# A change to a kernel

A Trainium2 kernel in raw Bass. Each change is traced through the code before it is run; then its result is given, and at the end why.

## The inputs

From the reference program:

~~~python
D_MODEL = 1024
BATCH = 1
SEQ = 512
DEPTH = 2
DEC_BATCH = 8
DEC_SEQ = 16
PAST_LEN = 256
CHUNK = 64
N_HEADS = 8
HEAD_DIM = 64
ATT_W = N_HEADS * HEAD_DIM
IDX_HEADS = 4
IDX_DIM = 64
TOPK_MAX = 256
CONV_W = 512
CONV_K = 3
D_FF = 2816
Q_BLOCK = 64
ROPE_THETA = 10000.0
EPS = 1e-6
NEG = -1e30
IDX_SCALE = (IDX_DIM ** -0.5) * (IDX_HEADS ** -0.5)
IN_SIZES = (ATT_W, ATT_W, ATT_W, IDX_HEADS * IDX_DIM, IDX_DIM, IDX_HEADS, CONV_W, CONV_W, CONV_W, 2 * D_MODEL)
W_IN_COLS = sum(IN_SIZES)
kernel_name = 'dsa_shortconv_macaron_stream_step'
_drawn_inputs = setup_inputs
def setup_inputs(seed: int = 0) -> dict:
    key = jax.random.key(seed)
    ks = jax.random.split(key, 20)
    f = jnp.float32
    def w(k, shape, fan_in):
        return jax.random.normal(k, shape, f) * (fan_in ** -0.5)
    def gain(k, shape):
        return 1.0 + 0.01 * jax.random.normal(k, shape, f)
    return {
        'x_prompt': jax.random.normal(ks[0], (BATCH, SEQ, D_MODEL), f),
        'x_sample': jax.random.normal(ks[1], (DEC_BATCH, DEC_SEQ, D_MODEL), f),
        'cache_k': jax.random.normal(ks[2], (DEPTH, DEC_BATCH, PAST_LEN, N_HEADS, HEAD_DIM), f),
        'cache_v': jax.random.normal(ks[3], (DEPTH, DEC_BATCH, PAST_LEN, N_HEADS, HEAD_DIM), f),
        'cache_kidx': jax.random.normal(ks[4], (DEPTH, DEC_BATCH, PAST_LEN, IDX_DIM), f),
        'state_conv': jax.random.normal(ks[5], (DEPTH, DEC_BATCH, CONV_K - 1, CONV_W), f),
        'ffn1_norm': gain(ks[6], (DEPTH, D_MODEL)),
        'ffn1_up': w(ks[7], (DEPTH, D_MODEL, 2 * D_FF), D_MODEL),
        'ffn1_down': w(ks[8], (DEPTH, D_FF, D_MODEL), D_FF),
        'mix_norm': gain(ks[9], (DEPTH, D_MODEL)),
        'w_in': w(ks[10], (DEPTH, D_MODEL, W_IN_COLS), D_MODEL),
        'conv_w': w(ks[11], (DEPTH, CONV_K, CONV_W), CONV_K),
        'w_branch': w(ks[12], (DEPTH, ATT_W + CONV_W, D_MODEL), ATT_W),
        'w_out': w(ks[13], (DEPTH, D_MODEL, D_MODEL), D_MODEL),
        'ffn2_norm': gain(ks[14], (DEPTH, D_MODEL)),
        'ffn2_up': w(ks[15], (DEPTH, D_MODEL, 2 * D_FF), D_MODEL),
        'ffn2_down': w(ks[16], (DEPTH, D_FF, D_MODEL), D_FF),
        'final_norm': gain(ks[17], (D_MODEL,)),
    }
def setup_inputs(seed=0):
    import zlib
    import numpy as np
    out = dict(_drawn_inputs(seed))
    spreads = {}
    factors = {'ffn1_norm': 4.025,
     'ffn2_norm': 51.784,
     'final_norm': 188.797,
     'mix_norm': 3.648,
     'cache_k': 3.185,
     'cache_v': 4.357}
    for name, (base, spread) in spreads.items():
        noise = np.random.default_rng([zlib.crc32(name.encode()), seed]).standard_normal(out[name].shape)
        drawn = base * np.exp(spread * noise) if base else spread * noise
        out[name] = __import__('jax').numpy.asarray(drawn.astype(out[name].dtype))
    for name, factor in factors.items():
        out[name] = (out[name] * factor).astype(out[name].dtype)
    return out
~~~

## The kernel

This version passes the check below. Parts that the changes do not touch are left out, as marked.

~~~python
from contextlib import ExitStack
import numpy as np
import concourse.bass as bass
from concourse import mybir
D_MODEL, SEQ, DEPTH, STREAMS, NEW, PAST = 1024, 512, 2, 8, 16, 256
HEADS, HD, ATT_W = 8, 64, 512
IDX_HEADS, CONV_W, D_FF = 4, 512, 2816
EPS = 1e-6
TOP_PROMPT = min(256, SEQ // 4)
TOP_STREAM = min(256, (PAST + NEW) // 4)
P = 128
T = SEQ + STREAMS * NEW
HALF = T // 2
KB = D_MODEL // P
TT = T // P
FB = D_FF // P
GROUPS = [8, 7, 7]
# ... lines 18 to 30 stand in the diff
NEG = -1e30
TAKEN = -3.0e38
MASK = -float(2 ** 100)
IDX_UNITS = [(t, h) for t in (3, 2, 1) for h in range(IDX_HEADS)] + [(4, h) for h in range(IDX_HEADS)]
IDX_COLS = {1: 2 * P, 2: 3 * P, 3: 4 * P, 4: PAST + P}
# ... lines 36 to 39 left out
for _b in range(STREAMS):
    ATT_UNITS.append(("stream", _b, 0))
    ATT_UNITS += [("prompt", (4 * _b + i) // HEADS, (4 * _b + i) % HEADS) for i in range(4)]
NU = len(ATT_UNITS)
GROUP_OF, _g = [], -1
for _kind, _, _h in ATT_UNITS:
    _g += 1 if _kind == "stream" or _h % 2 == 0 else 0
# ... lines 47 to 54 stand in the diff
    PIECES[_i * (NU + 1) // (LATE_CONV * KB)].append(divmod(_i, KB))
F = mybir.dt.float32
R = mybir.dt.float32r
B16 = mybir.dt.bfloat16
ALU = mybir.AluOpType
ACT = mybir.ActivationFunctionType
AX = mybir.AxisListType.X
def build(nc, wts, x_in, gains_in, cos_in, sin_in, ident_in, bmask_in, convw_in, state_in,
          kcache_in, vcache_in, kidx_in, y_out, k_out, v_out, ki_out, conv_out):
    ctx = ExitStack()
    with ctx:
        spot = [(nc.sbuf_base + 31) // 32 * 32]
        def at(name, shape, dt, offset):
            return nc.alloc_sbuf_tensor_at(name, shape, dt, offset=offset)
# ... lines 69 to 73 left out
        x, _ = new("x", [P, KB, T])
        h_hi, _ = new("h_hi", [P, KB, T], R)
        h_lo, _ = new("h_lo", [P, KB, T], R)
        g_hi, _ = new("g_hi", [P, KB, T], R)
        g_lo, _ = new("g_lo", [P, KB, T], R)
        w_raw, _ = new("w_raw", [P, 2, KB * P])
        w_hi, _ = new("w_hi", [P, 2, KB * P], R)
        w_lo, _ = new("w_lo", [P, 2, KB * P], R)
        m_hi, mix_at = new("m_hi", [P, KB, T], R)
        m_lo, _ = new("m_lo", [P, KB, T], R)
        part = 4 * T
        qT = at("qT", [P, AB, T], F, mix_at)
        kT = at("kT", [P, AB, T], F, mix_at + 4 * part)
        qiT = at("qiT", [P, 2, T], F, mix_at + 8 * part)
        kiT = at("kiT", [P, T], F, mix_at + 10 * part)
        v_sb = at("v_sb", [P, TT, ATT_W], F, mix_at + 11 * part)
        masks = at("masks", [P, 10 * P], B16, mix_at + 15 * part)
        cos_t, _ = new("cos_t", [P, T])
        sin_t, _ = new("sin_t", [P, T])
        r, _ = new("r", [P, T])
        sq, sq_at = new("sq", [P, T])
# ... lines 95 to 100 stand in the diff
        qi_diag = at("qi_diag", [P, 2, 4, P], F, cache_at + 12 * KB * P)
        assert 4 * 9 * P + 4 * SLOTS <= 8 * KB * P
        tmp, _ = new("tmp", [P, 3, T])
        prob, prob_at = new("prob", [P, 2, 4 * P])
        bmask_f = at("bmask_f", [P, P], F, prob_at)
        prob3 = at("prob3", [P, 4 * P], F, mix_at + 10 * part)
        pT = at("pT", [P, 2, 4 * P], F, mix_at + 8 * part)
        probs = [prob[:, 0, :], prob[:, 1, :], prob3[:, :]]
        s_mask, _ = new("s_mask", [P, IDX_COLS[4]], B16)
        bmask, _ = new("bmask", [P, P], B16)
        ident, _ = new("ident", [P, P])
        ident_b, _ = new("ident_b", [P, P], B16)
        spread, _ = new("spread", [P, 2, HEADS, NEW], B16)
        ones, _ = new("ones", [P, 1])
        gains, _ = new("gains", [P, (3 * DEPTH + 1) * KB])
        gain, _ = new("gain", [P, KB])
        convw, _ = new("convw", [P, CB, 3])
        state, _ = new("state", [P, CB, STREAMS, 2])
        tails, _ = new("tails", [P, CB, 2 + 2 * STREAMS])
        top8, _ = new("top8", [P, 4, 8])
        wi, _ = new("wi", [P, TT, IDX_HEADS])
        r_tok, _ = new("r_tok", [P, TT])
        neg_max, _ = new("neg_max", [P, 4])
        total, _ = new("total", [P, 4])
        inv, _ = new("inv", [P, 4])
        waited, _ = new("waited", [P, 1])
        lin = [ctx.enter_context(nc.psum_tensor(f"lin{i}", [P, 2, 512], F)) for i in range(2)]
# ... lines 128 to 133 stand in the diff
        def res(slot):
            return lin[slot][:, :, 0:HALF]
        def flat(slot):
            return lin[slot][:, :, :].rearrange("p a n -> p (a n)")
        class Signal:
            def __init__(self, name, per_layer, ahead=0):
                self.sem = ctx.enter_context(nc.semaphore(name))
                self.per_layer, self.ahead = per_layer, ahead
            def count(self, L, k):
                return L * self.per_layer + (k + self.ahead)
# ... lines 144 to 148 left out
        lo_ready = Signal("lo_ready", TILES)
        tile_done = Signal("tile_done", TILES)
        evacuated = Signal("evacuated", RESULTS, 2)
# ... lines 152 to 158 left out
        h_hi_done = Signal("h_hi_done", 3 * KB, KB)
        h_ready = Signal("h_ready", 3 * KB, KB)
        sum_done = Signal("sum_done", 3, 1)
        mean_done = Signal("mean_done", 3, 1)
# ... lines 163 to 173 stand in the diff
        idx_products = Signal("idx_products", 16)
        relu_done = Signal("relu_done", 16)
        idx_added = Signal("idx_added", 16)
        scores_ready = Signal("scores_ready", 1)
# ... lines 178 to 195 left out
        pv_done = Signal("pv_done", NU)
# ... lines 197 to 202 left out
        m_ready = Signal("m_ready", KB)
# ... lines 204 to 212 left out
        def _(sp):
            for s in range(2):
                sp.dma_start(w_raw[:, s, :], wts[s]).then_inc(raw_in[s], 16)
            with sp.Fori(0, ALL_TILES // 2) as i:
                for s in range(2):
                    sp.wait_ge(lo_ready.sem, 2 * i + (s + 1))
                    sp.dma_start(w_raw[:, s, :], wts[2 * i + (s + 2)]).then_inc(raw_in[s], 16)
        @block.gpsimd
        def _(pool):
            with pool.Fori(0, ALL_TILES // 2 + 1) as i:
                for s in range(2):
                    pool.wait_ge(hi_ready.sem, 2 * i + (s + 1))
                    nc.gpsimd.tensor_tensor(w_lo[:, s, :], w_raw[:, s, :], w_hi[:, s, :].bitcast(F),
                                            ALU.subtract).then_inc(lo_ready.sem, 1)
        @block.tensor
        def _(pe):
            def passes(out, s, c, rhs_hi, rhs_lo, first, last):
                whi, wlo = w_hi[:, s, c * P:(c + 1) * P], w_lo[:, s, c * P:(c + 1) * P]
                for n, (w, a) in enumerate(((whi, rhs_hi), (whi, rhs_lo), (wlo, rhs_hi))):
                    for half in range(2):
# ... lines 233 to 245 stand in the diff
                pe.wait_ge(evacuated.sem, evacuated.count(L, m - 1))
                pe.wait_ge(lo_ready.sem, lo_ready.count(L, n + 1))
                for c in range(KB):
                    if c == KB - 1:
                        sum_squares(L, p)
# ... lines 251 to 264 stand in the diff
                for half in range(2):
                    ins = nc.tensor.matmul(bank[:, 2 + half, 0:HALF], ones[:, 0:1].to_broadcast([P, P]),
                                           acc[:, half * HALF:(half + 1) * HALF], start=True, stop=True)
                ins.then_inc(sum_done.sem, 1)
# ... lines 269 to 288 left out
            def idx_unit(L, u):
                t, h = IDX_UNITS[u]
                out = bank[:, u % 4, :]
                lane = slice(64 * (h % 2), 64 * (h % 2) + 64)
                if u >= 4:
                    pe.wait_ge(relu_done.sem, relu_done.count(L, u - 3))
                if t < 4:
                    ins = nc.tensor.matmul(out[:, 0:IDX_COLS[t]], qiT[lane, h // 2, t * P:(t + 1) * P],
                                           kiT[lane, 0:IDX_COLS[t]], start=True, stop=True)
                else:
                    pe.wait_ge(qi_placed.sem, qi_placed.count(L, h + 1))
                    for pair in range(4):
                        nc.tensor.matmul(out[:, 0:PAST], qi_diag[:, h % 2, pair, :], ki_cache[:, pair, :],
                                         start=pair == 0, stop=pair == 3)
                    ins = nc.tensor.matmul(out[:, PAST:PAST + P], qiT[lane, h // 2, SEQ:T], kiT[lane, SEQ:T],
                                           start=True, stop=True)
                ins.then_inc(idx_products.sem, 1)
# ... lines 306 to 340 left out
            def weigh(L, u):
# ... lines 342 to 355 left out
                else:
                    lane = slice(64 * (h % 2), 64 * (h % 2) + 64)
                    for b in range(nb):
                        ins = nc.tensor.matmul(out[lane, 0:P], v_sb[:, b, h * HD:(h + 1) * HD],
                                               pT[:, u % 2, b * P:(b + 1) * P], start=b == 0, stop=b == nb - 1)
                ins.then_inc(pv_done.sem, 1)
            pe.wait_ge(ones_set, 1)
            with pe.Fori(0, DEPTH) as L:
# ... lines 364 to 401 stand in the diff
                pe.wait_ge(masks_ready.sem, masks_ready.count(L, 1))
                pe.wait_ge(evacuated.sem, evacuated.count(L, m))
                for step in range(NU + 3):
                    if step < NU:
                        logits(L, step)
                    for tile, c in PIECES[step]:
                        n, m = CONV_AT + EARLY_CONV + tile, CONV_RES + EARLY_CONV + tile
                        if c == 0:
                            pe.wait_ge(evacuated.sem, evacuated.count(L, m))
                            pe.wait_ge(lo_ready.sem, lo_ready.count(L, n + 1))
                        ins = passes(res(0), n % 2, c, h_hi[:, c, :], h_lo[:, c, :], c == 0, c == KB - 1)
                        if c == KB - 1:
                            ins.then_inc(tile_done.sem, 1)
# ... lines 415 to 418 left out
                with pe.Fori(0, KB // 2) as jj:
                    pe.wait_ge(o_kept.sem, o_kept.count(L, NG))
                    pe.wait_ge(evacuated.sem, evacuated.count(L, GATE_RES))
                    for j2 in range(2):
                        for s in range(2):
                            pe.wait_ge(evacuated.sem, evacuated.count(L, GATE_RES - 1 + 2 * j2 + s + 4 * jj))
                            ring = (3 * j2 + s) % 2
                            pe.wait_ge(lo_ready.sem, lo_ready.count(L, GATE_AT + 1 + 3 * j2 + s + 6 * jj))
                            for c in range(KB):
                                ins = passes(res(s), ring, c, h_hi[:, c, :], h_lo[:, c, :], c == 0, c == KB - 1)
                            ins.then_inc(tile_done.sem, 1)
                        ring = (3 * j2 + 2) % 2
                        pe.wait_ge(o_att_lo.sem, o_att_lo.count(L, AB))
                        pe.wait_ge(lo_ready.sem, lo_ready.count(L, GATE_AT + 3 + 3 * j2 + 6 * jj))
                        pe.wait_ge(mixed.sem, mixed.count(L, 3 * j2 + 6 * jj))
                        for part_ in range(2):
                            for c in range(AB):
                                b = part_ * AB + c
                                ins = passes(bank[:, 2 * part_:2 * part_ + 2, 0:HALF], ring, b,
# ... lines 438 to 446 stand in the diff
        def _(act):
            def split(L, k, i=0, step=2):
                s = k % 2
                act.wait_ge(tile_done.sem, L * TILES + (k - 1) + (step * i))
                act.wait_ge(raw_in[s], L * (8 * TILES) + 16 * (k // 2 + 1) + (8 * step) * i)
                nc.scalar.activation(w_hi[:, s, :], w_raw[:, s, :], ACT.Copy).then_inc(hi_ready.sem, 1)
# ... lines 453 to 457 left out
            def root(L, p):
                act.wait_ge(mean_done.sem, mean_done.count(L, p))
                nc.scalar.activation(tmp[:, 1, :], tmp[:, 0, :], ACT.Sqrt).then_inc(root_done.sem, 1)
            def closing(L, n0, m0, p):
                for j in range(KB):
                    split(L, n0 + j + 2)
                    def arrived():
                        if j:
                            act.wait_ge(acc_done.sem, acc_done.count(L, (p - 1) * KB + j))
                        act.wait_ge(evacuated.sem, evacuated.count(L, m0 + j + 1))
                    norm_block(j, arrived)
                root(L, p)
            def ffn(L, f, n0, m0):
                done = 0
                for g, nb in enumerate(GROUPS):
                    with act.Fori(0, nb) as i:
                        split(L, n0 + 2, i)
                        act.wait_ge(evacuated.sem, evacuated.count(L, m0 + 1 + 2 * i))
                        nc.scalar.activation(tmp[:, 1, :], tmp[:, 0, :], ACT.Silu).then_inc(silu_done.sem, 1)
                        split(L, n0 + 3, i)
                        act.wait_ge(evacuated.sem, evacuated.count(L, m0 + 2 + 2 * i))
                        nc.scalar.activation(g_hi[:, i, :], tmp[:, 2, :], ACT.Copy).then_inc(g_hi_done.sem, 1)
# ... lines 480 to 493 left out
            def place_qi(L, h):
                if h >= 2:
                    act.wait_ge(idx_products.sem, idx_products.count(L, 12 + h - 1))
                src = qiT[64 * (h % 2):64 * (h % 2) + 64, h // 2, SEQ:T].rearrange(
                    "p (pair par t) -> p pair par t", pair=4, par=2)
                for par in range(2):
                    dst = qi_diag[64 * par:64 * par + 64, h % 2, :, :].rearrange(
                        "p pair n -> p (pair n)")
                    dst = diagonal(dst, 16 * par, P + 2 * NEW, 4)
                    ins = nc.scalar.activation(dst, src[:, :, par, :], ACT.Copy)
                ins.then_inc(qi_placed.sem, 1)
            def load_cache(L, b):
                act.dma_start(caches[:, b % 2, 0, :], kcache_in[L, b]).then_inc(cache_in[b % 2].sem, 16)
                act.dma_start(caches[:, b % 2, 1, :], vcache_in[L, b]).then_inc(cache_in[b % 2].sem, 16)
            def place_q(L, b):
                if b >= 2:
                    act.wait_ge(logits_done.sem, logits_done.count(L, 5 * (b - 2) + 1))
                for par in range(2):
                    dst = q_diag[64 * par:64 * par + 64, b % 2, :, :].rearrange("p c n -> p (c n)")
                    dst = diagonal(dst, 16 * par, P + 2 * NEW, AB)
                    src = qT[64 * par:64 * par + 64, :, SEQ + NEW * b:SEQ + NEW * (b + 1)]
                    nc.scalar.activation(dst, src, ACT.Copy)
                nc.scalar.activation(spread[:, b % 2, :, :],
                                     ident_b[:, NEW * b:NEW * (b + 1)].unsqueeze(1).to_broadcast([P, HEADS, NEW]),
                                     ACT.Copy).then_inc(q_placed.sem, 1)
# ... lines 519 to 526 left out
            def take_turned(L, u):
                n = unit_columns(u)
                if u >= 2:
                    act.wait_ge(pv_done.sem, pv_done.count(L, u - 1))
                act.wait_ge(turned.sem, turned.count(L, u + 1))
                nc.scalar.activation(pT[:, u % 2, 0:n], turn_bank[:, 0:n], ACT.Copy).then_inc(pT_done.sem, 1)
# ... lines 533 to 535 left out
            for dst, src in ((ident[:, :], ident_in), (cos_t[:, :], cos_in), (sin_t[:, :], sin_in),
                             (bmask_f[:, :], bmask_in)):
                act.dma_start(dst, src).then_inc(consts_in, 16)
            for s in range(2):
                act.wait_ge(raw_in[s], 16)
                nc.scalar.activation(w_hi[:, s, :], w_raw[:, s, :], ACT.Copy).then_inc(hi_ready.sem, 1)
# ... lines 542 to 549 left out
            with act.Fori(0, DEPTH) as L:
                ffn(L, 0, FFN1_AT, 0)
                act.dma_start(convw[:, :, :], convw_in[L]).then_inc(layer_in.sem, 16)
                act.dma_start(state[:, :, :, :], state_in[L]).then_inc(layer_in.sem, 16)
                act.dma_start(ki_cache[:, :, :], kidx_in[L]).then_inc(layer_in.sem, 16)
                n = MIX_AT
                m = MIX_RES
                turns = 0
# ... lines 558 to 567 stand in the diff
                    ct, what = divmod(n - CONV_AT, 3)
                    if what == 1:
                        act.wait_ge(evacuated.sem, evacuated.count(L, m + 1))
                        nc.scalar.activation(tails[:, ct, 0:2], tmp[:, 1, SEQ - 2:SEQ], ACT.Copy)
                        nc.scalar.activation(
                            tails[:, ct, 2:].rearrange("p (b t) -> p b t", t=2),
                            tmp[:, 1, SEQ:T].rearrange("p (b t) -> p b t", t=NEW)[:, :, NEW - 2:NEW],
                            ACT.Copy).then_inc(tails_kept.sem, 1)
# ... lines 576 to 602 stand in the diff
                load_cache(L, 1)
                act.wait_ge(stored.sem, stored.count(L, 16))
                act.dma_start(k_out[L], kT[:, :, :]).then_inc(stored.sem, 16)
                act.dma_start(v_out[L], v_sb[:, :, :]).then_inc(stored.sem, 16)
                place_q(L, 0)
                for step in range(NU + 3):
                    if step < NU:
                        kind, b, _ = ATT_UNITS[step]
                        exps(L, step)
                        if kind == "stream" and b + 1 < STREAMS:
# ... lines 613 to 621 stand in the diff
                            conv_result(CONV_AT + EARLY_CONV + tile, CONV_RES + EARLY_CONV + tile)
                act.wait_ge(tails_kept.sem, tails_kept.count(L, CB))
                act.dma_start(conv_out[L], tails[:, :, :]).then_inc(tails_stored.sem, 16)
                act.wait_ge(o_kept.sem, o_kept.count(L, NG))
                for c in range(AB):
                    nc.scalar.activation(g_hi[:, c, :], qT[:, c, :], ACT.Copy).then_inc(o_att_hi.sem, 1)
                act.wait_ge(stored.sem, stored.count(L, 48))
                with act.Fori(0, KB // 2) as jj:
                    for j2 in range(2):
                        for s in range(2):
                            split(L, GATE_AT + 3 * j2 + s + 2, jj, 6)
                            act.wait_ge(evacuated.sem, evacuated.count(L, GATE_RES + 1 + 2 * j2 + s + 4 * jj))
                            nc.scalar.activation(tmp[:, s, :], tmp[:, s, :], ACT.Sigmoid).then_inc(gate_done.sem, 1)
                        split(L, GATE_AT + 3 * j2 + 4, jj, 6)
                        act.wait_ge(mixed.sem, mixed.count(L, 3 * j2 + 3 + 6 * jj))
                        nc.scalar.activation(m_hi[:, 2 * jj + j2, :], tmp[:, 2, :], ACT.Copy).then_inc(m_hi_done.sem, 1)
# ... lines 638 to 640 left out
            for j in range(KB):
                act.wait_ge(y_scaled, j + 1)
                act.dma_start(y_out[:, j * T:(j + 1) * T], x[:, j, :]).then_inc(y_stored, 16)
            act.wait_ge(y_stored, 16 * KB)
        @block.vector
        def _(dve):
            def leave(L, n, m, s, out, scaled_by, factor=None):
                dve.wait_ge(tile_done.sem, tile_done.count(L, n + 1))
# ... lines 649 to 653 left out
                ins.then_inc(evacuated.sem, 1)
# ... lines 655 to 689 left out
            def ffn(L, f, n0, m0):
                done = 0
                for g, nb in enumerate(GROUPS):
# ... lines 693 to 705 left out
                    if g < len(GROUPS) - 1:
                        with dve.Fori(0, KB // 2) as i:
                            for s in range(2):
                                dve.wait_ge(tile_done.sem, tile_done.count(L, n0 + s + 1 + 2 * i))
                                xb = x[:, 2 * i + s, :]
                                nc.vector.scalar_tensor_tensor(out=halves(xb), in0=res(s), scalar=0.5,
                                                               in1=halves(xb), op0=ALU.mult,
                                                               op1=ALU.add).then_inc(evacuated.sem, 1)
# ... lines 714 to 721 left out
            def add_head(L, u):
                t, h = IDX_UNITS[u]
                dve.wait_ge(relu_done.sem, relu_done.count(L, u + 1))
                part_ = prob[:, u % 2, 0:IDX_COLS[t]]
# ... lines 726 to 733 left out
            def choose_round(L, k):
                tiles = [t for t in (3, 2, 1, 4) if k < ROUNDS[t]]
                whole = {t: s_scores[:, :] if t == 4 else scores_of(t) for t in tiles}
                if k:
                    dve.wait_ge(top_taken.sem, top_taken.count(L, k))
                else:
                    dve.wait_ge(scores_ready.sem, scores_ready.count(L, 1))
                nc.vector.memset(waited[:, :], 0.0)
                for t in tiles:
                    ins = nc.vector.max(top8[:, t - 1, :], whole[t])
                ins.then_inc(top_found.sem, 1)
                dve.wait_ge(top_found.sem, top_found.count(L, k + 1))
                nc.vector.memset(waited[:, :], 0.0)
                for t in tiles:
                    ins = nc.vector.match_replace(whole[t], top8[:, t - 1, :], whole[t], TAKEN)
                ins.then_inc(top_taken.sem, 1)
            def masks_from_scores(L):
                dve.wait_ge(top_taken.sem, top_taken.count(L, NROUNDS))
                for t in (1, 2, 3):
                    at_ = t * (t + 1) * P // 2
                    nc.vector.tensor_scalar(masks[:, at_:at_ + IDX_COLS[t]], scores_of(t), -2e38, MASK,
                                            ALU.is_gt, ALU.mult)
                nc.vector.tensor_scalar(s_mask[:, :], scores_of(4), -2e38, MASK, ALU.is_gt,
                                        ALU.mult).then_inc(masks_ready.sem, 1)
                nc.vector.memset(q_diag[:, :, :, :], 0.0).then_inc(q_diag_cleared.sem, 1)
# ... lines 759 to 766 stand in the diff
            def convolve(L, ct):
                u, y = tmp[:, 1, :], tmp[:, 2, :]
                us = u[:, SEQ:T].rearrange("p (b t) -> p b t", t=NEW)
                ys = y[:, SEQ:T].rearrange("p (b t) -> p b t", t=NEW)
                w = [convw[:, ct, i:i + 1] for i in range(3)]
                st = state[:, ct, :, :]
                nc.vector.tensor_scalar(y, u, w[2], None, ALU.mult).then_inc(conv_step.sem, 1)
# ... lines 774 to 781 left out
                nc.vector.tensor_tensor(y, y, r[:, :], ALU.mult).then_inc(conv_step.sem, 1)
                dve.wait_ge(conv_step.sem, conv_step.count(L, 8 * ct + 8))
            def row_max(L, u):
                dve.wait_ge(logits_done.sem, logits_done.count(L, u + 1))
                nc.vector.tensor_reduce(out=neg_max[:, u % 3:u % 3 + 1], in_=logit_banks[u % 3][:, 0:unit_columns(u)],
                                        axis=AX, op=ALU.max, negate=True).then_inc(max_done.sem, 1)
            def normalise(L, u):
# ... lines 789 to 792 left out
                nc.vector.tensor_scalar(p_, p_, inv[:, u % 3:u % 3 + 1], None, ALU.mult).then_inc(prob_done.sem, 1)
            def keep_out(L, u):
                kind, a, h = ATT_UNITS[u]
                g = GROUP_OF[u]
                dve.wait_ge(pv_done.sem, pv_done.count(L, u + 1))
# ... lines 798 to 806 left out
            nc.vector.memset(ones[:, :], 1.0).then_inc(evacuated.sem, 1)
            nc.vector.memset(inv[:, :], 1.0).then_inc(evacuated.sem, 1)
            nc.vector.memset(neg_max[:, :], 0.0).then_inc(mixed.sem, 1)
            dve.wait_ge(evacuated.sem, 2)
# ... lines 811 to 819 left out
            nc.vector.tensor_copy(ident_b[:, :], ident[:, :]).then_inc(ident_in_place, 1)
            reciprocal_root(0, 0)
            with dve.Fori(0, DEPTH) as L:
# ... lines 823 to 825 left out
                nc.vector.memset(s_scores[:, PAST + P:SLOTS], -TAKEN).then_inc(diag_cleared.sem, 1)
                dve.wait_ge(diag_cleared.sem, diag_cleared.count(L, 1))
                nc.vector.memset(masks[0:64, 64:P], MASK)
                n, m = MIX_AT, MIX_RES
# ... lines 830 to 881 stand in the diff
                        if ct:
                            dve.wait_ge(o_conv_lo.sem, o_conv_lo.count(L, ct))
                        leave(L, n, m, s, tmp[:, 0, :], r[:, :])
                        dve.wait_ge(evacuated.sem, evacuated.count(L, m + 1))
                        nc.vector.tensor_tensor(tmp[:, 0, :], tmp[:, 0, :], r[:, :], ALU.mult).then_inc(cx_scaled.sem, 1)
                    elif what == 1:
                        if ct:
                            dve.wait_ge(tails_kept.sem, tails_kept.count(L, ct))
                        dve.wait_ge(tile_done.sem, tile_done.count(L, n + 1))
                        dve.wait_ge(cx_scaled.sem, cx_scaled.count(L, ct + 1))
                        nc.vector.tensor_tensor(halves(tmp[:, 1, :]), res(s), halves(tmp[:, 0, :]),
                                                ALU.mult).then_inc(evacuated.sem, 1)
                        dve.wait_ge(evacuated.sem, evacuated.count(L, m + 1))
                        convolve(L, ct)
                    else:
                        leave(L, n, m, s, tmp[:, 0, :], tmp[:, 2, :])
                        dve.wait_ge(o_conv_hi.sem, o_conv_hi.count(L, ct + 1))
# ... lines 899 to 905 stand in the diff
                        k += 1
                    if k == NROUNDS:
                        k += 1
                        masks_from_scores(L)
                for step in range(NU + 4):
                    if step < NU:
# ... lines 912 to 923 left out
                with dve.Fori(0, KB // 2) as jj:
                    for j2 in range(2):
# ... lines 926 to 928 left out
                        dve.wait_ge(tile_done.sem, tile_done.count(L, GATE_AT + 3 * j2 + 3 + 6 * jj))
                        nc.vector.tensor_tensor(halves(tmp[:, 0, :]), bank[:, 0:2, 0:HALF], halves(tmp[:, 0, :]),
                                                ALU.mult).then_inc(mixed.sem, 1)
                        nc.vector.tensor_tensor(halves(tmp[:, 1, :]), bank[:, 2:4, 0:HALF], halves(tmp[:, 1, :]),
                                                ALU.mult).then_inc(mixed.sem, 1)
                        dve.wait_ge(mixed.sem, mixed.count(L, 3 * j2 + 2 + 6 * jj))
                        nc.vector.tensor_tensor(tmp[:, 2, :], tmp[:, 0, :], tmp[:, 1, :], ALU.add).then_inc(mixed.sem, 1)
                        dve.wait_ge(m_hi_done.sem, m_hi_done.count(L, j2 + 1 + 2 * jj))
                        nc.vector.tensor_tensor(m_lo[:, 2 * jj + j2, :], tmp[:, 2, :],
                                                m_hi[:, 2 * jj + j2, :].bitcast(F), ALU.subtract).then_inc(m_ready.sem, 1)
# ... lines 939 to 941 left out
            for j in range(KB):
                nc.vector.scalar_tensor_tensor(out=x[:, j, :], in0=x[:, j, :], scalar=gain[:, j:j + 1], in1=r[:, :],
                                               op0=ALU.mult, op1=ALU.mult).then_inc(y_scaled, 1)
def unit_columns(u):
    kind, a, _ = ATT_UNITS[u]
# ... lines 947 to 949 left out
def kernel(x_prompt, x_sample, cache_k, cache_v, cache_kidx, state_conv, ffn1_norm, ffn1_up, ffn1_down,
# ... lines 951 to 959 left out
    def blocks(w):
# ... lines 961 to 963 left out
    def put(w):
        nonlocal n
        b = blocks(w)
        wts[n, :, :b.shape[1]] = b
        n += 1
    def put_ffn(up, down):
        f0 = 0
        for nb in GROUPS:
# ... lines 972 to 974 left out
            for j in range(KB):
                put(down[f0 * P:(f0 + nb) * P, j * P:(j + 1) * P])
            f0 += nb
    for L in range(DEPTH):
        put_ffn(a["ffn1_up"][L], a["ffn1_down"][L])
        sizes = (ATT_W, ATT_W, ATT_W, 256, 64, IDX_HEADS, CONV_W, CONV_W, CONV_W, D_MODEL, D_MODEL)
        q, k, v, qi, ki, w_idx, cb, cc, cx, ga, gb = np.split(a["w_in"][L], np.cumsum(sizes)[:-1], axis=1)
# ... lines 982 to 992 stand in the diff
            put(cols(cb, j))
        for j in range(KB):
            put(cols(ga, j))
            put(cols(gb, j))
            put(cols(a["w_branch"][L], j))
# ... lines 998 to 1003 left out
    for L in range(DEPTH):
        norms += [a["ffn1_norm"][L], a["mix_norm"][L], a["ffn2_norm"][L]]
    norms.append(a["final_norm"])
    half = HD // 2
# ... lines 1008 to 1036 left out
        args.append(nc.dram_tensor(name, v_.shape, F, kind="ExternalInput").ap())
    for name, shape in outs.items():
        args.append(nc.dram_tensor(name, shape, F, kind="ExternalOutput").ap())
# ... lines 1040 to 1052 left out
~~~

## The check

Each version is built for the chip and then run in the instruction-level simulator with its race detector on. The run must end, and the outputs must be finite and agree with the reference within bounds. A version can fail by a data race, a semaphore race, a deadlock, NaN or inf, wrong values, a read of memory that it has not written, or a refusal by the build. The simulator fills memory that was never written with NaN and refuses most reads of bytes that still belong to an earlier tile.

## Change 1, to the kernel above

~~~diff
--- before.py
+++ after.py
@@ -18,13 +18,15 @@
 AB = ATT_W // P
 CB = CONV_W // P
 FFN_TILES = 2 * FB + KB * len(GROUPS)
-PROJ = 2 + 1 + 1 + AB + AB + AB + 3 * CB
+Q_AT, K_AT, V_AT = 3, 3 + AB + 1, 3 + 2 * AB + 1
+PROJ = V_AT + KB // 2 + 3 * CB
+PROJ_RES = 3 + 2 * AB + 3 + 3 * CB
 MIX_TILES = PROJ + 3 * KB + KB
 FFN1_AT, MIX_AT, FFN2_AT = 0, FFN_TILES, FFN_TILES + MIX_TILES
 GATE_AT = MIX_AT + PROJ
 OUT_AT = GATE_AT + 3 * KB
 TILES = 2 * FFN_TILES + MIX_TILES
-MIX_RES, GATE_RES = FFN_TILES, FFN_TILES + PROJ
+MIX_RES, GATE_RES = FFN_TILES, FFN_TILES + PROJ_RES
 OUT_RES, FFN2_RES = GATE_RES + 2 * KB, GATE_RES + 3 * KB
 RESULTS = FFN2_RES + FFN_TILES
 ALL_TILES = DEPTH * TILES
@@ -47,8 +49,10 @@
     GROUP_OF.append(_g)
 LAST_OF = [u for u in range(NU) if u == NU - 1 or GROUP_OF[u + 1] != GROUP_OF[u]]
 NG = len(LAST_OF)
-CONV_AT, CONV_RES = MIX_AT + 4 + 3 * AB, MIX_RES + 4 + 3 * AB
+CONV_AT, CONV_RES = GATE_AT - 3 * CB, GATE_RES - 3 * CB
+assert TILES % 2 == RESULTS % 2 == MIX_AT % 2 == MIX_RES % 2 == CONV_AT % 2 == CONV_RES % 2 == 0
 EARLY_CONV = 6
+BEFORE_V = 6
 LATE_CONV = 3 * CB - EARLY_CONV
 PIECES = [[] for _ in range(NU + 3)]
 for _i in range(LATE_CONV * KB):
@@ -95,6 +99,7 @@
         acc, _ = new("acc", [P, T])
         q_diag = at("q_diag", [P, 2, AB, P], F, sq_at)
         caches, cache_at = new("caches", [P, 2, 2, KB * P])
+        wiT = at("wiT", [P, T], F, cache_at)
         scores = at("scores", [P, 9 * P], F, cache_at)
         s_scores = at("s_scores", [P, SLOTS], F, cache_at + 4 * 9 * P)
         ki_cache = at("ki_cache", [P, 4, PAST], F, cache_at + 8 * KB * P)
@@ -128,6 +133,7 @@
         bank = ctx.enter_context(nc.psum_tensor("bank", [P, 4, 512], F))
         logit_banks = [bank[:, 0, :], bank[:, 1, :], lin[1][:, 1, :]]
         turn_bank = bank[:, 2, :]
+        value_banks = [lin[1][:, 0, :]] + [bank[:, i, :] for i in range(4)]
         out_banks = [bank[:, 3, :], lin[1][:, 0, :]]
         def halves(ap):
             return ap.rearrange("p (a n) -> p a n", a=2)
@@ -163,11 +169,11 @@
         root_done = Signal("root_done", 3, 1)
         newton = Signal("newton", 15, 5)
         turned_r = Signal("turned_r", 1)
-        r_tok_done = Signal("r_tok_done", 1)
+        r_tok_done = Signal("r_tok_done", 2)
+        wi_copied = Signal("wi_copied", 1)
         swapped = Signal("swapped", 11)
         sin_done = Signal("sin_done", 11)
         roped = Signal("roped", 11)
-        wi_done = Signal("wi_done", 1)
         layer_in = Signal("layer_in", 48)
         diag_cleared = Signal("diag_cleared", 1)
         qi_placed = Signal("qi_placed", IDX_HEADS)
@@ -233,13 +239,16 @@
                         ins = nc.tensor.matmul(out[:, half, :], w, a[:, half * HALF:(half + 1) * HALF],
                                                start=first and n == 0, stop=last and n == 2)
                 return ins
-            def linear(L, n, m, s, hi, lo, blocks=KB, before_last=None):
+            def linear(L, n, m, s, hi, lo, blocks=KB, before_last=None, out=None, after_block=None):
+                out = res(s) if out is None else out
                 pe.wait_ge(evacuated.sem, evacuated.count(L, m - 1))
                 pe.wait_ge(lo_ready.sem, lo_ready.count(L, n + 1))
                 for c in range(blocks):
                     if before_last and c == blocks - 1:
                         before_last()
-                    ins = passes(res(s), s, c, hi[:, c, :], lo[:, c, :], c == 0, c == blocks - 1)
+                    ins = passes(out, s, c, hi[:, c, :], lo[:, c, :], c == 0, c == blocks - 1)
+                    if after_block:
+                        after_block()
                 ins.then_inc(tile_done.sem, 1)
             def first_linear(L, n, m, p):
                 s = n % 2
@@ -251,14 +260,16 @@
                     pe.wait_ge(h_ready.sem, h_ready.count(L, (p - 1) * KB + c + 1))
                     ins = passes(res(m % 2), s, c, h_hi[:, c, :], h_lo[:, c, :], c == 0, c == KB - 1)
                 ins.then_inc(tile_done.sem, 1)
-            def token_major(L, n, s, slot, width, out):
-                for t in range(TT):
-                    for c in range(KB):
-                        w = [z[:, s, c * width:(c + 1) * width] for z in (w_hi, w_lo)]
-                        tok = [z[:, c, t * P:(t + 1) * P] for z in (h_hi, h_lo)]
+            def value_tile(L, j):
+                n = MIX_AT + V_AT + j
+                pe.wait_ge(lo_ready.sem, lo_ready.count(L, n + 1))
+                for c in range(2):
+                    w = [z[:, n % 2, c * ATT_W:(c + 1) * ATT_W] for z in (w_hi, w_lo)]
+                    for t in range(TT):
+                        tok = [z[:, 2 * j + c, t * P:(t + 1) * P] for z in (h_hi, h_lo)]
                         for i, (a, b) in enumerate(((0, 0), (0, 1), (1, 0))):
-                            ins = nc.tensor.matmul(out(t), tok[a], w[b], start=c == 0 and i == 0,
-                                                   stop=c == KB - 1 and i == 2)
+                            ins = nc.tensor.matmul(value_banks[t], tok[a], w[b], start=j == c == i == 0,
+                                                   stop=2 * j + c == KB - 1 and i == 2)
                 ins.then_inc(tile_done.sem, 1)
             def sum_squares(L, p):
                 pe.wait_ge(acc_done.sem, acc_done.count(L, p * KB))
@@ -364,38 +375,46 @@
                 ffn(L, 0, FFN1_AT, 0)
                 first_linear(L, MIX_AT, MIX_RES, 1)
                 n, m = MIX_AT + 1, MIX_RES + 1
-                def proj():
+                units = iter(range(len(IDX_UNITS)))
+                def proj(after_block=None):
                     nonlocal n, m
-                    linear(L, n, m, n % 2, h_hi, h_lo)
+                    linear(L, n, m, n % 2, h_hi, h_lo, out=res(m % 2), after_block=after_block)
                     n, m = n + 1, m + 1
+                def next_unit():
+                    idx_unit(L, next(units))
                 proj()
                 proj()
+                pe.wait_ge(evacuated.sem, evacuated.count(L, m - 1))
+                for part_ in range(2):
+                    pe.wait_ge(lo_ready.sem, lo_ready.count(L, n + 1))
+                    for c in range(KB // 2):
+                        b = KB // 2 * part_ + c
+                        ins = passes(res(m % 2), n % 2, c, h_hi[:, b, :], h_lo[:, b, :], b == 0, b == KB - 1)
+                    ins.then_inc(tile_done.sem, 1)
+                    n += 1
+                m += 1
+                pe.wait_ge(wi_copied.sem, wi_copied.count(L, 1))
                 pe.wait_ge(newton.sem, newton.count(L, 5))
                 for t in range(TT):
-                    ins = nc.tensor.matmul(bank[:, 1, t:t + 1], r[0:1, t * P:(t + 1) * P], ones[0:1, 0:1],
-                                           start=True, stop=True)
+                    nc.tensor.matmul(bank[:, 1, t:t + 1], r[0:1, t * P:(t + 1) * P], ones[0:1, 0:1],
+                                     start=True, stop=True)
+                for t in range(TT):
+                    ins = nc.tensor.transpose(bank[:, 1, 8 + IDX_HEADS * t:8 + IDX_HEADS * (t + 1)],
+                                              wiT[64:64 + IDX_HEADS, t * P:(t + 1) * P],
+                                              ident[64:64 + IDX_HEADS, 64:64 + IDX_HEADS])
                 ins.then_inc(turned_r.sem, 1)
+                pe.wait_ge(roped.sem, roped.count(L, 3))
+                pe.wait_ge(r_tok_done.sem, r_tok_done.count(L, 2))
+                proj(next_unit)
+                pe.wait_ge(layer_in.sem, layer_in.count(L, 48))
+                proj(next_unit)
+                for _ in range(1 + AB):
+                    proj()
+                pe.wait_ge(relu_done.sem, relu_done.count(L, len(IDX_UNITS)))
                 pe.wait_ge(evacuated.sem, evacuated.count(L, m - 1))
-                pe.wait_ge(lo_ready.sem, lo_ready.count(L, n + 1))
-                token_major(L, n, n % 2, n % 2, IDX_HEADS,
-                            lambda t: flat(1)[:, t * IDX_HEADS:(t + 1) * IDX_HEADS])
-                n, m = n + 1, m + 1
-                proj()
-                pe.wait_ge(roped.sem, roped.count(L, 3))
-                pe.wait_ge(r_tok_done.sem, r_tok_done.count(L, 1))
-                for u in range(8):
-                    idx_unit(L, u)
-                proj()
-                pe.wait_ge(layer_in.sem, layer_in.count(L, 48))
-                for u in range(8, 16):
-                    idx_unit(L, u)
-                for _ in range(2 + AB):
-                    proj()
-                for j in range(AB):
-                    pe.wait_ge(evacuated.sem, evacuated.count(L, m - 1))
-                    pe.wait_ge(lo_ready.sem, lo_ready.count(L, n + 1))
-                    token_major(L, n, n % 2, n % 2, P, lambda t: flat(n % 2)[:, t * P:(t + 1) * P])
-                    n, m = n + 1, m + 1
+                for j in range(KB // 2):
+                    value_tile(L, j)
+                n, m = n + KB // 2, m + 3
                 for _ in range(EARLY_CONV):
                     proj()
                 pe.wait_ge(ident_in_place, 1)
@@ -438,9 +457,12 @@
                                              g_hi[:, b, :], g_lo[:, b, :], c == 0, c == AB - 1)
                         ins.then_inc(tile_done.sem, 1)
                 with pe.Fori(0, KB // 2) as i:
-                    pe.wait_ge(m_ready.sem, m_ready.count(L, KB))
+                    pe.wait_ge(m_ready.sem, m_ready.count(L, KB - 1))
+                    def last_sum():
+                        pe.wait_ge(m_ready.sem, m_ready.count(L, KB))
                     for s in range(2):
-                        linear(L, OUT_AT + s + 2 * i, OUT_RES + s + 2 * i, s, m_hi, m_lo)
+                        linear(L, OUT_AT + s + 2 * i, OUT_RES + s + 2 * i, s, m_hi, m_lo,
+                               before_last=last_sum if s == 0 else None)
                 ffn(L, 1, FFN2_AT, FFN2_RES)
             sum_squares(DEPTH, 0)
         @block.scalar
@@ -558,10 +580,15 @@
                 def swap_halves():
                     nonlocal turns
                     act.wait_ge(evacuated.sem, evacuated.count(L, m + 1))
+                    ki = turns == 2
                     for quarter in range(4):
                         to = 32 * (quarter ^ 1)
-                        ins = nc.scalar.activation(tmp[to:to + 32, 1, :], tmp[32 * quarter:32 * quarter + 32, 0, :],
-                                                   ACT.Copy)
+                        src = tmp[32 * (quarter % 2 if ki else quarter):, 0, :][0:32, :]
+                        ins = nc.scalar.activation(tmp[to:to + 32, 1, :], src, ACT.Copy)
+                    if ki:
+                        nc.scalar.activation(wiT[64:64 + IDX_HEADS, :], tmp[64:64 + IDX_HEADS, 0, :],
+                                             ACT.Copy).then_inc(wi_copied.sem, 1)
+                        ins = nc.scalar.activation(tmp[64:P, 2, :], tmp[0:64, 0, :], ACT.Copy)
                     ins.then_inc(swapped.sem, 1)
                     turns += 1
                 def conv_result(n, m):
@@ -576,27 +603,33 @@
                     if what == 2:
                         act.wait_ge(evacuated.sem, evacuated.count(L, m + 1))
                         nc.scalar.activation(g_hi[:, AB + ct, :], tmp[:, 0, :], ACT.Copy).then_inc(o_conv_hi.sem, 1)
-                for what in ["rope"] * 3 + ["wi"] + ["rope"] * (2 * AB) + ["v"] * AB + ["conv"] * EARLY_CONV:
-                    split(L, n + 2)
-                    if what == "rope":
-                        swap_halves()
-                    if n == MIX_AT + 4:
+                def turn_of(n):
+                    if n == MIX_AT + Q_AT + 2:
                         for u in range(8):
                             relu(L, u)
-                    if n == MIX_AT + 5:
+                    if n == MIX_AT + Q_AT + 3:
                         act.wait_ge(diag_cleared.sem, diag_cleared.count(L, 1))
+                        place_qi(L, 0)
+                        place_qi(L, 1)
                         for u in range(8, 12):
                             relu(L, u)
-                        place_qi(L, 0)
-                        place_qi(L, 1)
                         for h in range(IDX_HEADS):
                             relu(L, 12 + h)
                             if h + 2 < IDX_HEADS:
                                 place_qi(L, h + 2)
                         act.dma_start(ki_out[L], kiT[0:64, :]).then_inc(stored.sem, 16)
+                for what in (["rope"] * 3 + ["half", "rope"] + ["rope"] * (2 * AB - 1) + ["v"] * (KB // 2)
+                             + ["conv"] * EARLY_CONV):
+                    turn_of(n)
+                    split(L, n + 2)
+                    if what == "rope":
+                        swap_halves()
                     if what == "conv":
                         conv_result(n, m)
-                    n, m = n + 1, m + 1
+                    n += 1
+                    m += {"rope": 1, "conv": 1, "half": 0, "v": 0}[what]
+                    if n == MIX_AT + V_AT + KB // 2:
+                        m += 3
                 act.wait_ge(masks_ready.sem, masks_ready.count(L, 1))
                 load_cache(L, 0)
                 act.wait_ge(q_diag_cleared.sem, q_diag_cleared.count(L, 1))
@@ -613,9 +646,9 @@
                             place_q(L, b + 1)
                     if 0 <= step - 2 < NU:
                         take_turned(L, step - 2)
-                    if step % 5 == 4 and 1 <= step // 5 < STREAMS - 1:
-                        act.wait_ge(pv_done.sem, pv_done.count(L, 5 * (step // 5 - 1) + 1))
-                        load_cache(L, step // 5 + 1)
+                    if step % 5 == 4 and step // 5 + 2 < STREAMS:
+                        act.wait_ge(pv_done.sem, pv_done.count(L, 5 * (step // 5) + 1))
+                        load_cache(L, step // 5 + 2)
                     for tile, c in PIECES[step]:
                         if c == KB - 1:
                             split(L, CONV_AT + EARLY_CONV + tile + 2)
@@ -759,8 +792,12 @@
             def rope_result(L, n, m, s, out, turns, factor=None):
                 leave(L, n, m, s, tmp[:, 0, :], r[:, :], factor)
                 dve.wait_ge(evacuated.sem, evacuated.count(L, m + 1))
-                nc.vector.tensor_tensor(out, tmp[:, 0, :], cos_t[:, :], ALU.mult)
+                ki = turns == 2
+                rows = slice(0, 64) if ki else slice(0, P)
+                nc.vector.tensor_tensor(out[rows, :], tmp[rows, 0, :], cos_t[rows, :], ALU.mult)
                 dve.wait_ge(swapped.sem, swapped.count(L, turns + 1))
+                if ki:
+                    nc.vector.tensor_tensor(out[64:P, :], tmp[64:P, 2, :], cos_t[64:P, :], ALU.mult)
                 nc.vector.tensor_tensor(tmp[:, 1, :], tmp[:, 1, :], sin_t[:, :], ALU.mult).then_inc(sin_done.sem, 1)
                 dve.wait_ge(sin_done.sem, sin_done.count(L, turns + 1))
                 nc.vector.tensor_tensor(out, out, tmp[:, 1, :], ALU.add).then_inc(roped.sem, 1)
@@ -830,52 +867,49 @@
                 turns = 0
                 def rope_next(out, factor=None):
                     nonlocal n, m, turns
-                    rope_result(L, n, m, n % 2, out, turns, factor)
+                    rope_result(L, n, m, m % 2, out, turns, factor)
                     n, m, turns = n + 1, m + 1, turns + 1
                 dve.wait_ge(newton.sem, newton.count(L, 5))
                 rope_next(qiT[:, 0, :])
                 rope_next(qiT[:, 1, :])
                 rope_next(kiT[:, :])
+                n += 1
+                rope_next(qT[:, 0, :], HD ** -0.5)
                 dve.wait_ge(turned_r.sem, turned_r.count(L, 1))
                 nc.vector.tensor_copy(r_tok[:, :], bank[:, 1, 0:TT]).then_inc(r_tok_done.sem, 1)
-                dve.wait_ge(r_tok_done.sem, r_tok_done.count(L, 1))
-                dve.wait_ge(tile_done.sem, tile_done.count(L, n + 1))
-                nc.vector.scalar_tensor_tensor(
-                    out=wi[:, :, :], in0=flat(1)[:, 0:TT * IDX_HEADS].rearrange("p (t h) -> p t h", t=TT),
-                    scalar=(64 ** -0.5) * (IDX_HEADS ** -0.5),
-                    in1=r_tok[:, :].unsqueeze(2).to_broadcast([P, TT, IDX_HEADS]),
-                    op0=ALU.mult, op1=ALU.mult).then_inc(evacuated.sem, 1)
-                n, m = n + 1, m + 1
-                rope_next(qT[:, 0, :], HD ** -0.5)
+                nc.vector.tensor_scalar(
+                    wi[:, :, :], bank[:, 1, 8:8 + TT * IDX_HEADS].rearrange("p (t h) -> p t h", t=TT),
+                    (64 ** -0.5) * (IDX_HEADS ** -0.5), None, ALU.mult).then_inc(r_tok_done.sem, 1)
+                dve.wait_ge(r_tok_done.sem, r_tok_done.count(L, 2))
                 for u in range(8):
                     add_head(L, u)
                 rope_next(qT[:, 1, :], HD ** -0.5)
                 for u in range(8, 16):
                     add_head(L, u)
+                rope_next(qT[:, 2, :], HD ** -0.5)
                 dve.wait_ge(idx_added.sem, idx_added.count(L, 16))
                 for t in (1, 2, 3):
                     nc.vector.memset(scores_of(t)[0:64, IDX_COLS[t] - 64:IDX_COLS[t]], NEG)
                 own = s_scores[:, PAST:PAST + P]
                 nc.vector.tensor_tensor(own, own, bmask[:, :], ALU.add).then_inc(scores_ready.sem, 1)
                 k = 0
-                for c in range(2, AB):
-                    rope_next(qT[:, c, :], HD ** -0.5)
-                    choose_round(L, k)
-                    k += 1
+                rope_next(qT[:, 3, :], HD ** -0.5)
+                choose_round(L, k)
+                k += 1
                 for c in range(AB):
                     rope_next(kT[:, c, :])
                     choose_round(L, k)
                     k += 1
-                for c in range(AB):
-                    dve.wait_ge(tile_done.sem, tile_done.count(L, n + 1))
-                    nc.vector.tensor_tensor(v_sb[:, :, c * P:(c + 1) * P],
-                                            flat(n % 2)[:, 0:TT * P].rearrange("p (t f) -> p t f", t=TT),
-                                            r_tok[:, :].unsqueeze(2).to_broadcast([P, TT, P]),
-                                            ALU.mult).then_inc(evacuated.sem, 1)
-                    n, m = n + 1, m + 1
-                    for _ in range(2):
-                        choose_round(L, k)
-                        k += 1
+                for _ in range(BEFORE_V):
+                    choose_round(L, k)
+                    k += 1
+                n += KB // 2
+                dve.wait_ge(tile_done.sem, tile_done.count(L, n))
+                for t in range(TT):
+                    ins = nc.vector.tensor_scalar(v_sb[:, t, :], value_banks[t], r_tok[:, t:t + 1], None, ALU.mult)
+                    if t in (0, 1, TT - 1):
+                        ins.then_inc(evacuated.sem, 1)
+                m += 3
                 def conv_result(n, m, s):
                     ct, what = divmod(n - CONV_AT, 3)
                     if what == 0:
@@ -899,7 +933,7 @@
                         nc.vector.tensor_tensor(g_lo[:, AB + ct, :], tmp[:, 0, :], g_hi[:, AB + ct, :].bitcast(F),
                                                 ALU.subtract).then_inc(o_conv_lo.sem, 1)
                 for _ in range(EARLY_CONV):
-                    conv_result(n, m, n % 2)
+                    conv_result(n, m, m % 2)
                     n, m = n + 1, m + 1
                     if k < NROUNDS:
                         choose_round(L, k)
@@ -982,11 +1016,15 @@
         cols = lambda w, j: w[:, j * P:(j + 1) * P]
         put(cols(qi, 0))
         put(cols(qi, 1))
-        put(np.concatenate([ki, ki], axis=1))
-        put(w_idx)
-        for w in (q, k, v):
-            for j in range(AB):
-                put(cols(w, j))
+        put(np.concatenate([ki, w_idx, np.zeros((D_MODEL, P - HD - IDX_HEADS), f32)], axis=1))
+        put(cols(q, 0)[:D_MODEL // 2])
+        put(cols(q, 0)[D_MODEL // 2:])
+        for j in range(1, AB):
+            put(cols(q, j))
+        for j in range(AB):
+            put(cols(k, j))
+        for j in range(KB // 2):
+            put(v[2 * j * P:2 * (j + 1) * P])
         for j in range(CB):
             put(cols(cx, j))
             put(cols(cc, j))
~~~

### Trace

1. The hunks in order.
- Constants: `Q_AT, K_AT, V_AT` = 3, 8, 12. `PROJ` = 12+4+12 = 28, as before. `PROJ_RES` = 26 splits result numbering from tile numbering. `CONV_AT`, `CONV_RES`, `BEFORE_V` and an assert follow.
- Buffers: `wiT` aliases `cache_at`; `value_banks` is lin[1] bank 0 plus the four of `bank`.
- Signals: `r_tok_done` 2 per layer, new `wi_copied`, `wi_done` gone.
- PE: `linear` takes `out` and `after_block`; `value_tile` replaces `token_major`; q0 is two half tiles; transposes of `wiT`; index units sit inside projections; OUT waits `m_ready` in two steps.
- ACT: ki swap copies, `turn_of`, counters, earlier `load_cache`.
- DVE: ki rope, `wi`, round schedule, value evacuation, `m % 2` slots.
- Host: new tile order.

2. Numbers. FFN_TILES = 68, MIX_AT = MIX_RES = 68, GATE_AT = 96, GATE_RES = 94, CONV_AT = 84, CONV_RES = 82. OUT_AT = 120, OUT_RES = 110, FFN2 = 128/118, TILES = 196, RESULTS = 186. All the asserted values are even. The host puts 3+2+3+4+4+12 = 28 tiles, which equals PROJ.

3. Do the three engines number alike? On PE, tiles 68, 69, 70 carry results 68, 69, 70. Halves 71 and 72 carry result 71, q1..q3 are 73..75 with 72..74, k is 76..79 with 75..78, v is 80..83 with 79..81, and conv starts at 84/82. ACT adds 0 for "half" and "v", then `m += 3` at n = 84. DVE does `n += 1` before q0, so its `leave` waits tile_done for n = 72, both halves. Agreed.

4. Slot reuse. `evacuated.count(L, m - 1)` with ahead 2 means results through m-2 are out, so the slot must be `m % 2`. `proj` passes `out=res(m % 2)`, the halves use res(1) for 71, and DVE reads `m % 2`. The weight ring stays `n % 2`. OUT and FFN2 start even in both counters, so their fixed slots still match.

5. Half tiles: `b == 0` starts and `b == KB - 1` stops, with weight blocks c = 0..3 in each. The host cuts q column block 0 at row 512. The accumulation stays open across two tiles in lin[1], and nothing else on PE writes there meanwhile.

6. ki result: rows 0:64 are ki, and 64:68 are w_idx times r. Swap for ki: quarters 0..3 write rows 32, 0, 96, 64 from rows 0, 32, 0, 32, each 32 wide. ACT then copies rows 0:64 into `tmp[64:P, 2, :]`, and `swapped` goes on this last copy; ScalarE is strict FIFO. DVE reads the copy only after waiting `swapped` count 3, then multiplies by cos. So kiT's upper half duplicates the lower. Does ACT overwrite a live tmp plane 2? Its last DVE readers precede the evacuation of result 70 in DVE order, and ACT waits for that.

7. `wiT` is 2560 bytes at `cache_at`; scores shares them, while s_scores starts at +4608 and ki_cache at +8192. ACT writes rows 64:68, and PE reads exactly these after `wi_copied`. `add_head`, the writer of scores, comes after DVE's wait on `turned_r`, placed on the last transpose. The previous layer's cache reads are finished long before through the gate, FFN and evacuation chains.

8. Is `ident` read too early by PE? `pe.wait_ge(ident_in_place, 1)` comes after the early convolutions, later than the new transposes. However, PE waits `newton.count(L, 5)` first. DVE reaches mix-norm newton steps only after `tensor_copy(ident_b, ident)`, which reads the same bytes. The line with DVE's constants wait is left out, but that copy precedes all layer work. The order follows transitively.

9. Transpose operands: in [4, 128] at partition 64, identity [4, 4] at 64, out [128, 4] fp32 in bank 1, columns 8..27. The r matmuls fill columns 0..4. Each `start=True` clears bits but no data, and nothing accumulates there. DVE reads both, and PE waits `r_tok_done` 2 before unit 1 rewrites the bank. DVE itself waits for 2 before `add_head` reads `wi`. r is applied once.

10. Cycle between units and relus? PE tile 73 holds units 0..7; unit 4 waits relu 1. ACT reaches `turn_of(73)` after split(74) and q0's swap, both served by tile 72 and DVE. DVE adds heads 0..7 before evacuating result 72, and tile 73 does not need that. ACT then does split(75) (tile 73 done) and swap of q1. `turn_of(74)` places heads 0 and 1 before relus 8..11. Unit 12 needs placement 1; unit 14 needs placement 3, made after relu 12. Tile 74's weights were split at n = 72. No cycle.

11. Value tiles: PE waits `relu_done` 16, so ACT has left `bank`, and evacuated count 78, so result 77 in lin[1] is out. Result 78 is in lin[0], outside value_banks. `start=j == c == i == 0` is true once for each t, each in its own 2 KiB bank; stop comes at 2j+c = 7. N = 512 fits. Rows 2jP.. of v give two blocks of 512 columns, provided the unseen `blocks` cuts by 128 rows as for other tiles.

12. DVE waits tile_done for 84 tiles, scales by `r_tok[:, t:t+1]`, and increments at t = 0, 1, 4: three, matching. Conv result 82 goes to lin[0], free after 78. Result 83 uses lin[1] and waits count 82, all three v increments. The later logits wait count 88.

13. Rounds: 1 + 4 + 6 = 11 before the early conv, which can add six, reaching 17. The printed top counts give 128/8 = 16, so round 16 and the masks come at the fifth conv. The NROUNDS line is left out. `choose_round(0)` still waits `scores_ready`, whose operation precedes it.

14. Cache loads: step 4 loads stream 2 after pv of unit 0, step 29 loads stream 7 after unit 25, and step 34 gives 8, excluded. Does ACT at step 5b+4 block what PE needs? PE weighs unit 5b with pT that ACT copied at step 5b+2. The conv piece starts near steps 6, 13, 20, 27 and 34 use splits from earlier ACT steps. The buffer's K readers precede that pv on PE, so both reuse and semaphore waits are ordered.

15. OUT: `m_ready` KB-1 covers blocks 0..6; `last_sum` waits KB before block 7 for s = 0, and s = 1 follows on the same queue. ACT splits tile 121 after tile 119, before m_hi block 7, so PE's early start blocks nobody.

16. `wi_done` is removed; printed lines never use it. A hidden use would fail at build, but none is shown.

17. Weighing: no fault is found on the printed lines. The riskiest new access is PE's read of `wiT` and `ident`, closed by `wi_copied` and `newton.count(L, 5)`; next is value_banks reuse, closed by `relu_done` 16 and the evacuated waits. Residual risk lies in left-out lines and slight rounding of index weights before selection. The forecast is a pass.

Verdict before the run: it passes the check (chance of passing: 83 in 100).

### Result

The version failed with a data race.

~~~text
PsumBankConflict: PSUM bank conflict (core 0): PE WRITE(bank) and the earlier PE WRITE(bank) both use PSUM bank 5, partitions 0-31, and nothing orders them: the earlier instruction is PE instruction #3369 and engine PE is only synchronized with PE instructions through #3316. PSUM collision: two Tensor Engine matmuls from different row tiles (stationary operands at SBUF partitions 0 and 64, tiling mode 32x128) write the same PSUM bank quadrant (partitions 0-127 and 0-127) without ordering. The PE array runs different row tiles of one tiling mode concurrently; on trn2 this is NRT error 1004 (PSUM_COLLISION) at 4 or more fp32 columns per matmul and silently wrong sums at 1-2 columns.
Prior Instruction I-1284 :  PE Matmult out=[dt.float32@bank_set+516:[[2048, 128], [1, 1]]] in=[dt.float32@ones_87_set:[[1, 1], [1, 1]], dt.float32@r_67_set+512:[[640, 1], [1, 128]]] start_tensor_calc=True stop_tensor_calc=True tile_size=(32, 128) tile_position=(0, 0) 
Current Instruction I-1285 :  PE Matmult out=[dt.float32@bank_set+520:[[2048, 128], [1, 4]]] in=[dt.float32@ident_84_set+8256:[[128, 4], [1, 4]], dt.float32@wiT_72_set+40960:[[640, 4], [1, 128]]] start_tensor_calc=True stop_tensor_calc=True is_transpose=True tile_size=(32, 128) tile_position=(64, 0) 
~~~

## Trying a fix

The prior write I-1284 is the `r` matmul for t = 4: `r_67_set+512` is row 0, column 512, and output `bank_set+516` is element 4 of `bank[:, 1, :]`. The current I-1285 is the first transpose: `wiT_72_set+40960` is row 64, output element 8 of that bank. Both run in mode 32x128, from row tiles 0 and 64. PE issue order does not separate row tiles, so disjoint columns of PSUM bank 5 do not help. The change added the transposes at partition 64 behind matmuls at partition 0. A repair can be one row tile, two banks, or a wait or an explicit drain between them. `r` and `ones` hold the same values in every partition, so reading both at row 64 joins the tiles with no new wait. The index units, at rows 0 and 64, change lanes only between banks and wait on `relu_done` before a bank returns.

~~~diff
--- before.py
+++ after.py
@@ -397,5 +397,5 @@
                 pe.wait_ge(newton.sem, newton.count(L, 5))
                 for t in range(TT):
-                    nc.tensor.matmul(bank[:, 1, t:t + 1], r[0:1, t * P:(t + 1) * P], ones[0:1, 0:1],
+                    nc.tensor.matmul(bank[:, 1, t:t + 1], r[64:65, t * P:(t + 1) * P], ones[64:65, 0:1],
                                      start=True, stop=True)
                 for t in range(TT):
~~~

All ten instructions now use the row tile at partition 64 in mode 32x128, so their writes to bank 5 follow queue order. `newton` already covers every row of `r`, and the sum of squares goes to all partitions, so row 64 holds the values of row 0. No count or space changes. The remaining risk is a later fault that this stop hid, in the value banks, the cache loads or the selection rounds. Chance of passing: 83 in 100.

The patched version passed the check.

The run confirms that the printed order of writes now passes the check; the patched version was not run on a chip. The patch cures the fault: one row tile serves both loops, and no wait is added. That row 64 of `r` equals row 0 rests partly on left-out newton lines. No other printed place shows the same slip.

## Why change 1 failed

The deciding rule is in the message and in the Trainium skill's PSUM page: different row tiles of one tiling mode may not write one bank × quadrant at the same time, and software must order them. Before the change, only the `r` matmuls wrote that bank at this point, all from one row tile, so no order across row tiles was needed.

A chip would be exposed too: that page reports error 1004 at four or more columns and silently wrong sums at 1-2. This mix of one and four columns was not run on a chip.

The trace in hindsight. Step 9 failed. It placed the transpose operands "at partition 64", the `r` outputs in "columns 0..4" and the transposes in "columns 8..27" of bank 1, then said "Each `start=True` clears bits but no data, and nothing accumulates there". It tested overlap of bytes and accumulation, and never compared the row start of `r[0:1, ...]` with that of `wiT[64:...]`. Those two slices, the shared `bank[:, 1, ...]` and the absence of a wait between the loops showed the fault. Step 17 carried the error on: it found no fault on the printed lines and put the residual risk in left-out lines and rounding, while both loops are printed.

Results 79 to 81 in step 3 and the cache loads at steps 4 and 29 of the unit loop in step 14 hold.

To carry over. When a change adds a small-K matmul or transpose beside another on TensorE, compare the start partitions of their operands. If they use different row tiles of one tiling mode and the outputs share a bank and quadrant, look for a completion wait between them; disjoint columns and issue order do not suffice.
